# New SBUF offsets for the scratch buffers of the gated merge ahead of the output projection

A Trainium2 kernel in raw Bass, reviewed for correctness before it was run.

## The reference

~~~python
import math
import jax, jax.numpy as jnp
from jax import lax
import numpy as np
D_MODEL = 1024
BATCH = 1
SEQ = 512
DEPTH = 1
CHUNK = 64
N_MEM = 256
EPS = 1e-6
A_HEADS = 4
A_QK_DIM = 64
A_V_DIM = 2 * A_QK_DIM
A_WIDTH = A_HEADS * A_V_DIM
Q_BLOCK = 128
REL_BUCKETS = 32
REL_MAX_DIST = 128
B_HEADS = 4
B_K_DIM = 128
B_V_DIM = 128
B_WIDTH = B_HEADS * B_V_DIM
CONV_WIDTH = 4
X_HEADS = 4
X_HEAD_DIM = D_MODEL // X_HEADS
N_EXPERTS = 32
TOP_K = 4
D_FF = 1024
SWIGLU_LIMIT = 7.0
SWIGLU_ALPHA = 1.702
MOE_BLOCK = 128
IN_SPLIT_SIZES = (
    A_HEADS * 2 * A_QK_DIM,
    A_HEADS * 2 * A_QK_DIM,
    A_WIDTH,
    B_HEADS * B_K_DIM,
    B_HEADS * B_K_DIM,
    B_WIDTH,
    B_WIDTH,
    B_HEADS,
    B_HEADS,
    D_MODEL,
    D_MODEL,
)
IN_COLS = 512 + 512 + 512 + 512 + 512 + 512 + 512 + 4 + 4 + 1024 + 1024
kernel_name = "hybrid_diffattn_gdn_moe_block"
def rmsnorm(x, g):
    xf = x.astype(jnp.float32)
    y = xf * lax.rsqrt(jnp.mean(xf * xf, axis=-1, keepdims=True) + EPS)
    return (y * g.astype(jnp.float32)).astype(x.dtype)
def l2norm(t):
    return t * lax.rsqrt(jnp.sum(t * t, axis=-1, keepdims=True) + EPS)
def split_in(proj):
    idx = [int(i) for i in np.cumsum(IN_SPLIT_SIZES)[:-1]]
    return jnp.split(proj, idx, axis=-1)
def t5_bucket(rel):
    half = REL_BUCKETS // 2
    max_exact = half // 2
    ret = jnp.where(rel > 0, half, 0)
    n = jnp.abs(rel)
    large = max_exact + (jnp.log(jnp.maximum(n, 1).astype(jnp.float32) / max_exact)
                         / math.log(REL_MAX_DIST / max_exact) * (half - max_exact)).astype(jnp.int32)
    large = jnp.minimum(large, half - 1)
    return ret + jnp.where(n < max_exact, n, large)
def diff_attention(qa, ka, va, rel_bias, lam):
    B_, S_ = qa.shape[0], qa.shape[1]
    q = qa.reshape(B_, S_, A_HEADS, 2, A_QK_DIM)
    k = ka.reshape(B_, S_, A_HEADS, 2, A_QK_DIM)
    v = va.reshape(B_, S_, A_HEADS, A_V_DIM)
    nqb = S_ // Q_BLOCK
    qblocks = q.reshape(B_, nqb, Q_BLOCK, A_HEADS, 2, A_QK_DIM).swapaxes(0, 1)
    k_pos = jnp.arange(S_, dtype=jnp.int32)
    k_chunk = k_pos // CHUNK
    scale = A_QK_DIM ** -0.5
    def block(args):
        qb, bi = args
        q_pos = bi * Q_BLOCK + jnp.arange(Q_BLOCK, dtype=jnp.int32)
        logits = jnp.einsum('bqhmd,bkhmd->bhmqk', qb, k).astype(jnp.float32) * scale
        bias = rel_bias[t5_bucket(k_pos[None, :] - q_pos[:, None])].astype(jnp.float32)
        logits = logits + jnp.transpose(bias, (2, 0, 1))[None, :, None]
        mask = k_chunk[None, :] <= (q_pos // CHUNK)[:, None]
        p = jax.nn.softmax(jnp.where(mask, logits, -jnp.inf), axis=-1)
        pd = p[:, :, 0] - lam * p[:, :, 1]
        return jnp.einsum('bhqk,bkhd->bqhd', pd.astype(v.dtype), v)
    o = lax.map(block, (qblocks, jnp.arange(nqb, dtype=jnp.int32)))
    return o.swapaxes(0, 1).reshape(B_, S_, A_HEADS, A_V_DIM)
def causal_conv(x, w):
    return lax.conv_general_dilated(
        x, w[:, None, :].astype(x.dtype), window_strides=(1,), padding=[(CONV_WIDTH - 1, 0)],
        dimension_numbers=('NWC', 'WIO', 'NWC'), feature_group_count=x.shape[-1])
def chunk_gated_delta_rule(q, k, v, g, beta):
    B_, S_, H, dk = q.shape
    dv = v.shape[-1]
    N = S_ // CHUNK
    def chunks(t):
        return t.reshape(B_, N, CHUNK, H, -1).transpose(0, 3, 1, 2, 4)
    q = chunks(q) * (dk ** -0.5)
    k = chunks(k)
    v = chunks(v)
    g = g.reshape(B_, N, CHUNK, H).transpose(0, 3, 1, 2)
    beta = beta.reshape(B_, N, CHUNK, H).transpose(0, 3, 1, 2)
    gc = jnp.cumsum(g, axis=-1)
    kb = k * beta[..., None]
    vb = v * beta[..., None]
    idx = jnp.arange(CHUNK)
    incl = idx[:, None] >= idx[None, :]
    strict = idx[:, None] > idx[None, :]
    decay = jnp.exp(jnp.where(incl, gc[..., :, None] - gc[..., None, :], -jnp.inf))
    L = jnp.einsum('bhnid,bhnjd->bhnij', kb, k) * jnp.where(strict, decay, 0.0)
    tri = jnp.eye(CHUNK, dtype=jnp.float32) + L
    rhs = jnp.concatenate([vb, kb * jnp.exp(gc)[..., None]], axis=-1)
    sol = lax.linalg.triangular_solve(tri, rhs, left_side=True, lower=True)
    u, w = sol[..., :dv], sol[..., dv:]
    qk = jnp.einsum('bhnid,bhnjd->bhnij', q, k) * decay
    q_dec = q * jnp.exp(gc)[..., None]
    g_last = gc[..., -1]
    k_dec = k * jnp.exp(g_last[..., None] - gc)[..., None]
    def step(S, xs):
        u_i, w_i, qk_i, qd_i, kd_i, gl_i = xs
        v_new = u_i - jnp.einsum('bhcd,bhde->bhce', w_i, S)
        o = jnp.einsum('bhcd,bhde->bhce', qd_i, S) + jnp.einsum('bhij,bhje->bhie', qk_i, v_new)
        S = S * jnp.exp(gl_i)[..., None, None] + jnp.einsum('bhcd,bhce->bhde', kd_i, v_new)
        return S, o
    xs = tuple(jnp.moveaxis(t, 2, 0) for t in (u, w, qk, q_dec, k_dec, g_last))
    S0 = jnp.zeros((B_, H, dk, dv), jnp.float32)
    _, o = lax.scan(step, S0, xs)
    return o.transpose(1, 0, 3, 2, 4).reshape(B_, S_, H, dv)
def cross_attention(h, m, w_q, w_kv, w_o):
    B_, S_ = h.shape[0], h.shape[1]
    q = (h @ w_q).reshape(B_, S_, X_HEADS, X_HEAD_DIM)
    kv = m @ w_kv
    k = kv[..., :D_MODEL].reshape(B_, m.shape[1], X_HEADS, X_HEAD_DIM)
    v = kv[..., D_MODEL:].reshape(B_, m.shape[1], X_HEADS, X_HEAD_DIM)
    logits = jnp.einsum('bqhd,bkhd->bhqk', q, k).astype(jnp.float32) * (X_HEAD_DIM ** -0.5)
    p = jax.nn.softmax(logits, axis=-1).astype(v.dtype)
    o = jnp.einsum('bhqk,bkhd->bqhd', p, v).reshape(B_, S_, D_MODEL)
    return o @ w_o
def moe(h, w_router, b_router, w_mlp1, b_mlp1, w_mlp2, b_mlp2):
    B_, S_, D = h.shape
    T = B_ * S_
    A = T * TOP_K
    hf = h.reshape(T, D)
    logits = (hf @ w_router + b_router).astype(jnp.float32)
    top_val, top_idx = lax.top_k(logits, TOP_K)
    wts = jax.nn.softmax(top_val, axis=-1)
    e_flat = top_idx.reshape(A).astype(jnp.int32)
    tok_flat = jnp.repeat(jnp.arange(T, dtype=jnp.int32), TOP_K)
    w_flat = wts.reshape(A)
    order = jnp.argsort(e_flat, stable=True)
    se, st, sw = e_flat[order], tok_flat[order], w_flat[order]
    counts = jnp.zeros((N_EXPERTS,), jnp.int32).at[e_flat].add(1)
    start = jnp.cumsum(counts) - counts
    nblk = (counts + MOE_BLOCK - 1) // MOE_BLOCK
    blk_end = jnp.cumsum(nblk)
    blk_start = blk_end - nblk
    dest = blk_start[se] * MOE_BLOCK + (jnp.arange(A, dtype=jnp.int32) - start[se])
    NB = A // MOE_BLOCK + N_EXPERTS
    P = NB * MOE_BLOCK
    row_tok = jnp.full((P,), T, jnp.int32).at[dest].set(st)
    block_e = jnp.minimum(jnp.searchsorted(blk_end, jnp.arange(NB, dtype=jnp.int32), side='right'),
                          N_EXPERTS - 1).astype(jnp.int32)
    xs = jnp.concatenate([hf, jnp.zeros((1, D), hf.dtype)], axis=0)[row_tok].reshape(NB, MOE_BLOCK, D)
    def expert_block(args):
        xb, e = args
        hid = xb @ w_mlp1[e] + b_mlp1[e]
        glu = jnp.minimum(hid[:, :D_FF], SWIGLU_LIMIT)
        lin = jnp.clip(hid[:, D_FF:], -SWIGLU_LIMIT, SWIGLU_LIMIT)
        act = glu * jax.nn.sigmoid(SWIGLU_ALPHA * glu) * (lin + 1.0)
        return act @ w_mlp2[e] + b_mlp2[e]
    ys = lax.map(expert_block, (xs, block_e)).reshape(P, D)
    contrib = ys[dest] * sw[:, None].astype(ys.dtype)
    y = jnp.zeros((T, D), ys.dtype).at[st].add(contrib)
    return y.reshape(B_, S_, D).astype(h.dtype)
def setup_inputs(seed: int = 0) -> dict:
    key = jax.random.key(seed)
    ks = jax.random.split(key, 32)
    f32 = jnp.float32
    def nrm(k, shape, scale):
        return jax.random.normal(k, shape, f32) * scale
    def gain(k, shape):
        return 1.0 + 0.02 * jax.random.normal(k, shape, f32)
    L, D, E, F = DEPTH, D_MODEL, N_EXPERTS, D_FF
    dt = jnp.exp(jax.random.uniform(ks[10], (L, B_HEADS), f32, math.log(1e-3), math.log(1e-1)))
    return {
        "x": nrm(ks[0], (BATCH, SEQ, D), 1.0),
        "mem": nrm(ks[1], (BATCH, N_MEM, D), 1.0),
        "g_mix": gain(ks[2], (L, D)),
        "w_in": nrm(ks[3], (L, D, IN_COLS), D ** -0.5),
        "rel_bias": nrm(ks[4], (REL_BUCKETS, A_HEADS), 0.5),
        "lambda_q1": nrm(ks[5], (L, A_QK_DIM), 0.1),
        "lambda_k1": nrm(ks[6], (L, A_QK_DIM), 0.1),
        "lambda_q2": nrm(ks[7], (L, A_QK_DIM), 0.1),
        "lambda_k2": nrm(ks[8], (L, A_QK_DIM), 0.1),
        "g_subln": gain(ks[9], (L, A_V_DIM)),
        "conv_w": nrm(ks[11], (L, CONV_WIDTH, 2 * B_HEADS * B_K_DIM + B_WIDTH), CONV_WIDTH ** -0.5),
        "a_log": jnp.log(jax.random.uniform(ks[12], (L, B_HEADS), f32, 1.0, 16.0)),
        "dt_bias": dt + jnp.log(-jnp.expm1(-dt)),
        "g_out_b": gain(ks[13], (L, B_V_DIM)),
        "w_up_a": nrm(ks[14], (L, A_WIDTH, D), A_WIDTH ** -0.5),
        "w_up_b": nrm(ks[15], (L, B_WIDTH, D), B_WIDTH ** -0.5),
        "w_out": nrm(ks[16], (L, D, D), D ** -0.5),
        "g_xattn": gain(ks[17], (L, D)),
        "g_mem": gain(ks[18], (L, D)),
        "w_q_x": nrm(ks[19], (L, D, D), D ** -0.5),
        "w_kv_x": nrm(ks[20], (L, D, 2 * D), D ** -0.5),
        "w_o_x": nrm(ks[21], (L, D, D), D ** -0.5),
        "g_moe": gain(ks[22], (L, D)),
        "w_router": nrm(ks[23], (L, D, E), D ** -0.5),
        "b_router": nrm(ks[24], (L, E), 0.01),
        "w_mlp1": nrm(ks[25], (L, E, D, 2 * F), D ** -0.5),
        "b_mlp1": nrm(ks[26], (L, E, 2 * F), 0.01),
        "w_mlp2": nrm(ks[27], (L, E, F, D), F ** -0.5),
        "b_mlp2": nrm(ks[28], (L, E, D), 0.01),
        "g_final": gain(ks[29], (D,)),
    }
def reference(x, mem, g_mix, w_in, rel_bias, lambda_q1, lambda_k1, lambda_q2, lambda_k2, g_subln,
              conv_w, a_log, dt_bias, g_out_b, w_up_a, w_up_b, w_out, g_xattn, g_mem, w_q_x, w_kv_x,
              w_o_x, g_moe, w_router, b_router, w_mlp1, b_mlp1, w_mlp2, b_mlp2, g_final):
    B_, S_ = x.shape[0], x.shape[1]
    f32 = jnp.float32
    for l in range(DEPTH):
        lambda_init = 0.8 - 0.6 * math.exp(-0.3 * l)
        h = rmsnorm(x, g_mix[l])
        qa, ka, va, qb, kb, vb, zb, ab, bb, gate_a, gate_b = split_in(h @ w_in[l])
        lam = (jnp.exp(jnp.sum(lambda_q1[l].astype(f32) * lambda_k1[l].astype(f32)))
               - jnp.exp(jnp.sum(lambda_q2[l].astype(f32) * lambda_k2[l].astype(f32))) + lambda_init)
        oa = diff_attention(qa, ka, va, rel_bias, lam)
        oa = (rmsnorm(oa, g_subln[l]) * (1.0 - lambda_init)).reshape(B_, S_, A_WIDTH)
        qkv = jax.nn.silu(causal_conv(jnp.concatenate([qb, kb, vb], axis=-1), conv_w[l]))
        qc = qkv[..., :B_HEADS * B_K_DIM].reshape(B_, S_, B_HEADS, B_K_DIM).astype(f32)
        kc = qkv[..., B_HEADS * B_K_DIM:2 * B_HEADS * B_K_DIM].reshape(B_, S_, B_HEADS, B_K_DIM).astype(f32)
        vc = qkv[..., 2 * B_HEADS * B_K_DIM:].reshape(B_, S_, B_HEADS, B_V_DIM).astype(f32)
        beta = jax.nn.sigmoid(bb.astype(f32))
        g = -jnp.exp(a_log[l].astype(f32)) * jax.nn.softplus(ab.astype(f32) + dt_bias[l].astype(f32))
        ob = chunk_gated_delta_rule(l2norm(qc), l2norm(kc), vc, g, beta).astype(x.dtype)
        ob = (rmsnorm(ob, g_out_b[l]) * jax.nn.silu(zb.reshape(B_, S_, B_HEADS, B_V_DIM))).reshape(B_, S_, B_WIDTH)
        merged = jax.nn.sigmoid(gate_a) * (oa @ w_up_a[l]) + jax.nn.sigmoid(gate_b) * (ob @ w_up_b[l])
        x = x + merged @ w_out[l]
        x = x + cross_attention(rmsnorm(x, g_xattn[l]), rmsnorm(mem, g_mem[l]), w_q_x[l], w_kv_x[l], w_o_x[l])
        x = x + moe(rmsnorm(x, g_moe[l]), w_router[l], b_router[l], w_mlp1[l], b_mlp1[l], w_mlp2[l], b_mlp2[l])
    return rmsnorm(x, g_final)
_drawn_inputs = setup_inputs
def setup_inputs(seed=0):
    import zlib
    import numpy as np
    out = dict(_drawn_inputs(seed))
    spreads = {}
    factors = {'lambda_q1': 36.076,
     'g_xattn': 4.15,
     'g_mem': 3.785,
     'b_mlp1': 32.964,
     'b_mlp2': 37.603,
     'g_final': 8.599,
     'g_moe': 4.141,
     'b_router': 5.578}
    for name, (base, spread) in spreads.items():
        noise = np.random.default_rng([zlib.crc32(name.encode()), seed]).standard_normal(out[name].shape)
        drawn = base * np.exp(spread * noise) if base else spread * noise
        out[name] = __import__('jax').numpy.asarray(drawn.astype(out[name].dtype))
    for name, factor in factors.items():
        out[name] = (out[name] * factor).astype(out[name].dtype)
    return out
~~~

## The kernel before

This version read memory that it had not written, or went out of bounds:

~~~text
RuntimeError: Attempt to read data for sbuf tensor VX_166 (id: 123) accessed memory that's potentially conflicting with
  - msum_f_167 (line 220, 
~~~

Parts that the change does not touch are left out, as marked.

~~~python
import math
from contextlib import ExitStack
import numpy as np
import concourse.bass as bass
from concourse import mybir
P = 128
F32 = mybir.dt.float32
BF16 = mybir.dt.bfloat16
I32 = mybir.dt.int32
U32 = mybir.dt.uint32
F32R = mybir.dt.float32r
ALU = mybir.AluOpType
ACT = mybir.ActivationFunctionType
AX = mybir.AxisListType
KB = 1024
D = 1024
S = 512
C = S // P
K = D // P
H = 4
MEM = 256
CHUNK = 64
NCH = S // CHUNK
E = 32
TOPK = 4
FF = 1024
REL = 32
EPS = 1e-6
LIMIT, ALPHA = 7.0, 1.702
LAMBDA_INIT = 0.8 - 0.6 * math.exp(0.0)
A_SCALE = 64 ** -0.5
B_SCALE = 128 ** -0.5
X_SCALE = 256 ** -0.5
NEG = -1e30
MAXBLK = E + S * TOPK // P
EMPTY = 65536.0
RELW = 640
UNITS_BLK = 12
UNIT = 4 * 512
HI_RING = 6
# ... lines 41 to 45 left out
QA, KA, VA, QB, KBC, VB, ZB = (i * 512 for i in range(7))
AB = 3584
GA = 3592
GB = GA + D
(C_ID, C_U, C_LST, C_BLK, C_M1, C_M2, C_M4, C_M8, C_M16, C_M32, C_ONES, C_TRI, C_IOTA) = (i * P for i in range(13))
V_MIX, V_X, V_MEM, V_MOE, V_CONV, V_SUB, V_OUT = 0, 8, 16, 24, 32, 80, 81
# ... lines 52 to 75 left out
LEVELS = ((2, C_M2), (4, C_M4), (8, C_M8), (16, C_M16), (32, C_M32))
UNITS = [(qt, h) for qt in range(C) for h in range(H)]
# ... lines 78 to 89 left out
STEPS = trunk_schedule()
# ... lines 91 to 124 left out
            t.add("F", (v, c), "act")
            if c >= 1:
                if v < len(LEVELS) - 1:
                    t.add("Pm", (v, c - 1), "dve")
                t.add("Qm", (v, c - 1), "dve")
        if v < len(LEVELS) - 1:
            t.add("Pm", (v, C - 1), "dve")
        t.add("Qm", (v, C - 1), "dve")
    for c in range(C):
        t.add("wT", c, "act")
        t.add("u", c, "dve")
    for kind, i in STEPS:
        if kind == "score":
            t.add("s0", i, "dve")
            t.add("s1", i, "dve")
        elif kind == "turn":
            t.add("pT", i, "act")
        elif kind == "value":
            t.add("oa", i, "act")
        else:
            if i > 0:
                t.add("ws", i, "dve")
            t.add("ob", i, "act")
            if i < NCH - 1:
                t.add("st", i, "dve")
    for c in range(C):
        t.add("z", c, "act")
    for h in range(H):
        t.add("oaT", h, "act")
    for k in range(K):
        t.add("mT", k, "dve")
    for h in range(H):
        t.add("obT", h, "act")
    for j in range(K):
        t.add("kx", j, "act")
    for i in range(4):
        t.add("vx", i, "act")
    for half in range(2):
        for n, by in (("ga", "act"), ("upa", "dve"), ("gb", "act"), ("upb", "dve")):
            for j in range(4):
                t.add(n, (half, j), by)
    for half in range(2):
        for c in range(C):
            t.add("wo", (half, c), "dve")
    for k in range(K):
        t.add("h2T", k, "dve")
    for j in range(K):
        t.add("qx", j, "act")
    for h in range(H + 1):
        if h < H:
            for c in range(C):
                t.add("xs", (h, c), "act")
        if h >= 1:
            for m in range(2):
                t.add("xp", (h - 1, m), "act")
            for m in range(2):
                t.add("xo", (h - 1, m), "dve")
    for half in range(2):
        for c in range(C):
            t.add("wx", (half, c), "dve")
    for k in range(K):
        t.add("h3T", k, "act")
    t.add("log", 0, "dve")
    t.add("rank", 0, "dve")
    t.add("obl", 0, "dve")
    t.add("tab", 0, "dve")
    t.add("eid", 0, "dve")
    return t
TILES = plan_tiles()
def weight_blocks():
    b = [("in", QA, ("qa", 3)), ("in", KA, ("ka", 3)), ("in", VA, ("va", 3)),
         ("in", QB, ("cv", 3)), ("in", KBC, ("cv", 7)), ("in", VB, ("cv", 11)), ("in", ZB, ("z", 3)),
         ("kv", 0, ("kx", 3)), ("kv", 512, ("kx", 7)), ("kv", 1024, ("vx", 1)), ("kv", 1536, ("vx", 3))]
    for half in range(2):
        b += [("in", GA + 512 * half, ("ga", (half, 3))), ("upa", 512 * half, ("upa", (half, 3))),
              ("in", GB + 512 * half, ("gb", (half, 3))), ("upb", 512 * half, ("upb", (half, 3)))]
    for half in range(2):
        b.append(("out", 512 * half, ("wo", (half, 3))))
    for half in range(2):
        b.append(("qx", 512 * half, ("qx", 4 * half + 3)))
    for half in range(2):
        b.append(("ox", 512 * half, ("wx", (half, C - 1))))
    return b
BLOCKS = weight_blocks()
BLOCK_OF = {last: n for n, (_, _, last) in enumerate(BLOCKS)}
NSLOT = 2
SPLIT = [n for n, (_, _, last) in enumerate(BLOCKS) if last[0] in ("kx", "vx", "ga", "gb", "wo", "qx", "wx")]
def build(nc, A, out):
    scratch = lambda name, shape: nc.dram_tensor(name, shape, F32, kind="Internal").ap()
    bias_dram = scratch("bias_lines", [H, P, RELW])
    xn_dram = scratch("normed_tokens", [S, D])
    y_dram = scratch("expert_rows", [S * TOPK, D])
    base = 16512
    MOEBUF, XOFF, RING = 7968, 32544, 48992
    def at(name, off, shape, dt=F32):
        return nc.alloc_sbuf_tensor_at(name, [P] + shape, dt, offset=base + off)
    ident = at("ident", 0, [P])
    o = 512
    rows_in = at("rows_in", o, [MAXBLK], U32)
    rows_out = at("rows_out", o + 192, [MAXBLK], U32)
    blk_onehot = at("blk_onehot", o + 384, [MAXBLK], BF16)
    blk_expert = at("blk_expert", o + 480, [MAXBLK], I32)
    n_blocks = at("n_blocks", o + 672, [1], I32)
    top_w = at("top_w", o + 704, [C * TOPK])
    cur_in = at("cur_in", o + 800, [1], U32)
    cur_out = at("cur_out", o + 832, [1], U32)
    fin_ss = at("fin_ss", o + 864, [C])
    fin_r = at("fin_r", o + 896, [C])
    bias_parts = at("bias_parts", 1824, [2 * FF + D], BF16)
    xg = at("xg", MOEBUF, [D])
    yrow = at("yrow", MOEBUF + 4 * KB, [D])
    e_glu = at("e_glu", MOEBUF + 16 * KB, [512])
    e_sig = at("e_sig", MOEBUF + 18 * KB, [512])
    e_lin = at("e_lin", MOEBUF + 20 * KB, [512])
    e_act = at("e_act", MOEBUF + 22 * KB, [512])
    X = at("X", XOFF, [C, D])
    w_land = [at(f"w_land{u}", RING + u * 8 * KB, [UNIT]) for u in range(UNITS_BLK)]
    w_lo = [at(f"w_lo{u}", RING + u * 8 * KB, [UNIT], F32R) for u in range(UNITS_BLK)]
    w_hi = at("w_hi", RING + 96 * KB, [HI_RING, UNIT], F32R)
    xgT_hi = at("xgT_hi", RING + 144 * KB, [K, P], F32R)
    xgT_lo = at("xgT_lo", RING + 148 * KB, [K, P], F32R)
    actT_hi = at("actT_hi", RING + 152 * KB, [K, P], F32R)
    actT_lo = at("actT_lo", RING + 156 * KB, [K, P], F32R)
    tri = at("tri", 1824, [10 * P])
    lowb = MOEBUF
    bias_t = at("bias_t", lowb, [H, 512])
    s_buf = [at("s_buf0", lowb + 8 * KB, [2, 512]), at("s_buf1", RING + 80 * KB, [2, 512])]
    pT = [at("pT0", lowb + 12 * KB, [4, P]), at("pT1", RING + 84 * KB, [4, P])]
    Fbuf = at("Fbuf", lowb + 14 * KB, [2, 512])
    state = at("state", lowb + 14 * KB, [2, H, P])
    state_d = at("state_d", lowb + 18 * KB, [H, P])
    cst = at("cst", lowb + 20 * KB, [3 * P])
    o = lowb + 20 * KB + 1536
    vrow = at("vrow", o, [P])
    vcol = at("vcol", o + 512, [82])
    small = [o + 1024 - 8 + 8]
    def tiny(name, shape, dt=F32):
        n = int(np.prod(shape)) * 4
        n = (n + 31) // 32 * 32
        t = at(name, small[0], shape, dt)
        small[0] += n
        assert small[0] <= XOFF, name
        return t
    g_raw = tiny("g_raw", [C, 2 * H])
    beta = tiny("beta", [C, H])
    g_log = tiny("g_log", [C, H])
    gtmp = tiny("gtmp", [C, H])
    gcs = tiny("gcs", [4, C, H])
    e_gc = tiny("e_gc", [C, H])
    e_tail = tiny("e_tail", [C, H])
    e_last = tiny("e_last", [2, C, H])
    R = RING
    hT = at("hT", R, [K, S])
    qaT = at("qaT", R + 16 * KB, [H, S])
    kaT = at("kaT", R + 24 * KB, [H, S])
    va = at("va", R + 32 * KB, [C, 512])
    G0 = R + 40 * KB
    Kk = at("Kk", G0, [C, H, P])
    KBG = at("KBG", G0 + 8 * KB, [C, H, P])
    V = at("V", G0 + 16 * KB, [C, H, P])
    Q = at("Q", G0 + 24 * KB, [C, H, P])
    KT = at("KT", G0 + 32 * KB, [H, S])
    QT = at("QT", G0 + 40 * KB, [H, S])
    QDT = at("QDT", G0 + 48 * KB, [H, S])
    DEC = at("DEC", G0 + 56 * KB, [C, H, P])
    DECT = at("DECT", G0 + 64 * KB, [C, H, P])
    OA = at("OA", R + 112 * KB, [C, H, P])
    OAT = at("OAT", R + 120 * KB, [H, S])
    tw_hi = [at("tw_hi0", lowb + 8 * KB, [4, 512], F32R), at("tw_hi1", R + 112 * KB, [4, 512], F32R)]
    wslot_lo = [at(f"wslot_lo{i}", R + (128 + 16 * i) * KB, [K, 512], F32R) for i in range(NSLOT)]
    hT_hi = [at("hT_hi0", R + 32 * KB, [4, S], F32R), at("hT_hi1", lowb, [4, S], F32R)]
    hT_lo = at("hT_lo", R, [K, S], F32R)
    mT_hi = at("mT_hi", G0 + 8 * KB, [K, MEM], F32R)
    mT_lo = at("mT_lo", G0, [K, MEM], F32R)
    MT_hi = at("MT_hi", G0, [K, S], F32R)
    MT_lo = at("MT_lo", R + 16 * KB, [K, S], F32R)
    H2_hi = at("H2_hi", R, [K, S], F32R)
    H2_lo = at("H2_lo", G0, [K, S], F32R)
    OX_hi = at("OX_hi", G0, [K, S], F32R)
    OX_lo = at("OX_lo", R, [K, S], F32R)
    wslot = [at(f"wslot{i}", R + (128 + 16 * i) * KB, [K, 512]) for i in range(NSLOT)]
    w_ab = at("w_ab", R + 112 * KB, [K, 2 * H])
    lam_in = at("lam_in", R + 113 * KB, [8])
    bias_w = at("bias_w", R + 113 * KB + 64, [H])
    rel_oh = at("rel_oh", R + 114 * KB, [RELW])
    bias_l = at("bias_l", G0 + 32 * KB, [H, RELW])
    al_bc = at("al_bc", R + 119 * KB + 768, [2 * H])
    conv = at("conv", G0 + 56 * KB, [2, 512])
    convs = at("convs", G0 + 60 * KB, [2, 512])
    sqb = at("sqb", G0 + 64 * KB, [C * H, P])
    Dm = at("Dm", G0 + 32 * KB, [C, H, P])
    DmT = at("DmT", G0 + 40 * KB, [C, H, P])
    WT = at("WT", G0 + 8 * KB, [C, H, P])
    Ub = V
    OB = at("OB", G0 + 56 * KB, [C, H, P])
    Z = at("Z", G0 + 32 * KB, [C, H, P])
    OBT = at("OBT", G0 + 40 * KB, [H, S])
    M = at("M", G0, [2, D])
    KX = at("KX", G0 + 48 * KB, [K, MEM])
    VX = at("VX", G0 + 64 * KB, [2, D])
    msum_f = at("msum_f", G0 + 60 * KB, [4, 512])
    SG = at("SG", G0 + 16 * KB, [4, 512])
    SG2 = at("SG2", G0 + 24 * KB, [4, 512])
    mtmp = at("mtmp", G0 + 56 * KB, [512])
    HN = at("HN", G0 + 16 * KB, [C, D])
    H2T = at("H2T", R, [K, S])
    QX = at("QX", R + 16 * KB, [K, S])
    PT = at("PT", R + 32 * KB, [2, 2, 512])
    EP = at("EP", G0 + 56 * KB, [2, C, MEM])
    g_moe_row = at("g_moe_row", R + 108 * KB, [D])
    w_r = at("w_r", lowb + 4 * KB, [K, E])
    b_r = at("b_r", lowb + 5 * KB, [E])
    logits = at("logits", lowb + 5 * KB + 128, [C, E])
    r0 = lowb + 5 * KB + 640
    top8 = at("top8", r0, [C, 8])
    top8i = at("top8i", r0 + 128, [C, 8], U32)
    topf = at("topf", r0 + 256, [C, TOPK])
    tsum = at("tsum", r0 + 320, [C])
    rk = at("rk", r0 + 384, [C * TOPK])
    osel = at("osel", r0 + 448, [C * TOPK])
    jb = at("jb", r0 + 512, [C * TOPK])
    slot = at("slot", r0 + 576, [C * TOPK])
    blk = at("blk", r0 + 640, [C * TOPK])
    rt1 = at("rt1", r0 + 704, [C * TOPK])
    aid1 = at("aid1", r0 + 768, [C * TOPK])
    cnt = at("cnt", r0 + 832, [E])
    extra = at("extra", r0 + 960, [E])
    oend = at("oend", r0 + 1088, [3, E])
    ostart = at("ostart", r0 + 1472, [3, E])
    ocol = at("ocol", r0 + 1856, [2])
    ecol = at("ecol", r0 + 1888, [1])
    aid_in = at("aid_in", r0 + 1920, [C * TOPK])
    ext1 = at("ext1", r0 + 1984, [E])
    hot = at("hot", R + 144 * KB, [C * TOPK, E])
    msums = at("msums", R + 146 * KB, [2 * C + 1, E])
    msum = msums[:, C:2 * C, :]
    hprod = at("hprod", R + 148 * KB, [C * TOPK, E])
    ranks = at("ranks", R + 150 * KB, [C, E])
    slot_hot = at("slot_hot", R + 128 * KB, [C * TOPK, P])
    blk_hot = at("blk_hot", R + 136 * KB, [C * TOPK, MAXBLK])
    oh_f = at("oh_f", R + 152 * KB, [MAXBLK])
    tabf = at("tabf", R + 152 * KB + 256, [MAXBLK])
    tabz = at("tabz", R + 152 * KB + 512, [MAXBLK])
    b_rows = at("b_rows", G0 + 56 * KB, [2 * FF + D])
    b_hi = at("b_hi", R + 72 * KB, [3 * D], BF16)
    b_mid = at("b_mid", R + 78 * KB, [3 * D], BF16)
    yk = at("yk", RING, [C, TOPK, D])
    g_fin = at("g_fin", RING + 64 * KB, [D])
    fin_sq = at("fin_sq", RING + 68 * KB, [D])
    n_ss, n_rst = tiny("n_ss", [16]), tiny("n_rst", [16])
    a_mx, a_sum, a_rs = tiny("a_mx", [2]), tiny("a_sum", [2]), tiny("a_rs", [2])
    x_mx, x_sum = tiny("x_mx", [8]), tiny("x_sum", [8])
    lam_e, lam = tiny("lam_e", [2]), tiny("lam", [1])
    with ExitStack() as ctx:
        sem = lambda n: ctx.enter_context(nc.semaphore(n))
        bank = [ctx.enter_context(nc.psum_tensor(f"bank{i}", [P, 512], F32)) for i in range(8)]
        filled = sem("psum_filled")
        freed = {"act": sem("read_out_by_scalar"), "dve": sem("read_out_by_vector")}
        ld_const, ld_x, ld_vec, ld_misc = sem("ld_const"), sem("ld_x"), sem("ld_vec"), sem("ld_misc")
        ld_w = [sem(f"ld_weights{i}") for i in range(NSLOT)]
        tw_hi_set, tw_lo_set, tw_used = sem("trunk_high_part_set"), sem("trunk_low_part_set"), sem("trunk_half_block_used")
        h_high, h_low, mT_high, h2_high = sem("h_high_part_set"), sem("h_low_part_set"), sem("mem_high_part_set"), sem("h2_high_part_set")
        merged_low = sem("merged_parts_set")
        v_step, a_step = sem("vector_step"), sem("scalar_step")
        lam_prod, bline_out, bias_ld = sem("lam_prod"), sem("bias_line_out"), sem("bias_loaded")
        sq_done, var_done, rstd_done = sem("squares_summed"), sem("variance_ready"), sem("rstd_ready")
        normed = sem("normed_rows_ready")
        silu_done = sem("silu_ready")
        g_pre, g_ready, g_cum, g_exp = sem("gate_logit_ready"), sem("softplus_ready"), sem("gate_sums_ready"), sem("gate_exp_ready")
        qn_done, qd_done, kv_done = sem("q_normed"), sem("q_decayed"), sem("k_v_scaled")
        dec_in, dec_exp, L_done = sem("decay_exponent"), sem("decay_ready"), sem("L_ready")
        q_used = sem("masked_L_ready")
        inv_done = sem("inverse_updated")
        s_in, s_exp, s_prob = sem("scores_ready"), sem("score_exp"), sem("probs_ready")
        x_again, mem_ld = sem("ld_x_again"), sem("ld_mem")
        x_max, x_exp, x_prob = sem("x_max_ready"), sem("x_exp_ready"), sem("x_probs_ready")
        xn_out = sem("normed_tokens_out")
        ld_route, ld_gm = sem("ld_router"), sem("ld_g_moe")
        r_step, w_exp = sem("routing_ready"), sem("expert_weight_exp")
        row_order = sem("row_moves_issued")
        pool_step, e_fin = sem("rows_cleared"), sem("expert_row_added")
        ld_b = sem("ld_expert_biases")
        b_ready = sem("bias_parts_ready")
        hot_ready = sem("slot_onehots_ready")
        tab_ready = sem("tables_ready")
        ld_u = [sem(f"ld_unit{u}") for u in range(UNITS_BLK)]
        hi_set, lo_set = sem("unit_high_part_set"), sem("unit_low_part_set")
        used = sem("units_used")
        idx_set, gath, turned = sem("row_numbers_set"), sem("rows_gathered"), sem("rows_turned")
        xgT_h, xgT_set = sem("token_columns_high"), sem("token_columns_set")
        glu_c, sig_c, act_c = sem("glu_ready"), sem("sigmoid_ready"), sem("act_ready")
        actT_p, actT_h, actT_c = sem("act_turned"), sem("act_columns_high"), sem("act_columns_set")
        hid_read, lin_c = sem("hidden_read_out"), sem("linear_ready")
        y_set, scat = sem("y_rows_set"), sem("rows_scattered")
        e_step = sem("expert_vector_step")
        ld_g, fin_sq_s, fin_var, fin_rs, fin_out, out_done = sem("ld_final_gain"), sem("final_squares"), sem("final_variance"), sem("final_rstd"), sem("final_rows"), sem("out_done")
        def wait_filled(eng, name, i):
            eng.wait_ge(filled, TILES.at[name, i][0] + 1)
        def wait_read(eng, name, i):
            _, by, nth = TILES.at[name, i]
            eng.wait_ge(freed[by], nth + 1)
        def after(last):
            return BLOCK_OF[last] + 1
        def wait_tw_slot(eng, n, part):
            i = SPLIT.index(n)
            if i > 0:
                if part == 0:
                    eng.wait_ge(tw_used, i)
                else:
                    wait_filled(eng, *BLOCKS[SPLIT[i - 1]][2])
            elif part == 0:
                wait_filled(eng, "ob", NCH - 1)
                wait_filled(eng, "oa", len(UNITS) - 1)
            else:
                wait_filled(eng, "oaT", H - 1)
        def tile_of(name, i):
            return bank[TILES.at[name, i][0] % 8]
        def wait_for(eng, s, value):
            if not (isinstance(value, int) and value <= 0):
                eng.wait_ge(s, value)
        def every_block(eng, body):
            nb = eng.value_load(n_blocks[0:1, 0:1], min_val=E, max_val=MAXBLK - 1)
            body(0)
            with eng.Fori(1, nb) as b:
                body(b)
            return nb
        def bc(ap, m):
            return ap.unsqueeze(2).to_broadcast([ap.shape[0], ap.shape[1], m])
        ld_fin = [sem(f"ld_rows{c}") for c in range(C)]
        block = ctx.enter_context(nc.Block())
        @block.sync
        def _(sp):
            sp.dma_start(vrow[0:82, :], A["vectors"]).then_inc(ld_vec, 16)
            sp.dma_start(ident[:, :], A["consts"][:, C_ID:C_ID + P]).then_inc(ld_const, 16)
            for c in range(C):
                sp.dma_start(X[:, c, :], A["x"][c * P:(c + 1) * P, :]).then_inc(ld_x, 16)
            sp.dma_start(tri[:, 0:9 * P], A["consts"][:, C_U:C_ONES]).then_inc(ld_const, 16)
            sp.dma_start(cst[:, :], A["consts"][:, C_ONES:C_IOTA + P]).then_inc(ld_const, 16)
            sp.dma_start(lam_in[0:64, 0:4], A["lambdas"]).then_inc(ld_misc, 16)
            sp.dma_start(bias_w[0:REL, :], A["rel_bias"]).then_inc(ld_misc, 16)
            sp.dma_start(rel_oh[0:REL, :], A["onehot"]).then_inc(ld_misc, 16)
            sp.dma_start(w_ab[:, :, :], A["w_in"][:, AB:AB + 2 * H].rearrange("(k p) n -> p k n", p=P)).then_inc(ld_misc, 16)
            sp.dma_start(al_bc[:, 0:H], A["a_log"].to_broadcast([P, H])).then_inc(ld_misc, 16)
            sp.dma_start(al_bc[:, H:2 * H], A["dt_bias"].to_broadcast([P, H])).then_inc(ld_misc, 16)
            src = {"in": A["w_in"], "kv": A["w_kv_x"], "upa": A["w_up_a"], "upb": A["w_up_b"],
                   "out": A["w_out"], "qx": A["w_q_x"], "ox": A["w_o_x"]}
            for n, (name, col, _) in enumerate(BLOCKS):
                if n >= NSLOT:
                    wait_filled(sp, *BLOCKS[n - NSLOT][2])
                w = src[name][:, col:col + 512].rearrange("(k p) n -> p k n", p=P)
                sp.dma_start(wslot[n % NSLOT][:, 0:w.shape[1], :], w).then_inc(ld_w[n % NSLOT], 16)
                if n == 2:
                    wait_read(sp, "bv", H)
                    sp.dma_start(bias_dram.rearrange("h q x -> q h x"), bias_l[:, :, :]).then_inc(bline_out, 16)
                    sp.wait_ge(bline_out, 16)
                    for h in range(H):
                        line = bass.AP(tensor=bias_dram.tensor, offset=h * P * RELW + P - 1, ap=[[RELW - 1, P], [1, 512]])
                        sp.dma_start(bias_t[:, h, :], line).then_inc(bias_ld, 16)
                    wait_filled(sp, "hT", K - 1)
                    sp.dma_start(X[:, :, :], A["x"].rearrange("(c p) d -> p c d", p=P)).then_inc(x_again, 16)
                if n == 6:
                    wait_filled(sp, "ob", NCH - 1)
                    sp.dma_start(M[:, :, :], A["mem"].rearrange("(c p) d -> p c d", p=P)).then_inc(mem_ld, 16)
            wait_filled(sp, "gb", (1, 3))
            sp.dma_start(w_r[:, :, :], A["w_router"].rearrange("(k p) n -> p k n", p=P)).then_inc(ld_route, 16)
            sp.dma_start(b_r[:, :], A["b_router"].to_broadcast([P, E])).then_inc(ld_route, 16)
            sp.dma_start(ecol[0:E, :], A["ecol"]).then_inc(ld_route, 16)
            sp.dma_start(aid_in[:, :], A["assign"]).then_inc(ld_route, 16)
            wait_filled(sp, "xo", (H - 1, 1))
            wait_filled(sp, "xp", (H - 1, 1))
            for part in range(3):
                rows = slice(part * E, (part + 1) * E)
                sp.dma_start(b_rows[rows, 0:2 * FF], A["b_mlp1"]).then_inc(ld_b, 16)
                sp.dma_start(b_rows[rows, 2 * FF:], A["b_mlp2"]).then_inc(ld_b, 16)
            sp.dma_start(g_moe_row[:, :], A["g_moe"].to_broadcast([P, D])).then_inc(ld_gm, 16)
            def load_unit(e, b, u):
                w, _, k, col = unit_place(u)
                rows = (A["w_mlp1"], A["w_mlp2"])[w][bass.ds(e, 1)].rearrange("a (k p) n -> p (a k) n", p=P)
                wait_for(sp, used, b * UNITS_BLK + u + 1 - UNITS_BLK)
                sp.dma_start(w_land[u][:, :].rearrange("p (k n) -> p k n", k=4), rows[:, k:k + 4, col:col + 512]).then_inc(ld_u[u], 16)
            for u in (2, 3, 4, 11):
                load_unit(0, 0, u)
            sp.wait_ge(b_ready, 1)
            for u in (9, 10):
                load_unit(0, 0, u)
            wait_filled(sp, "wx", (1, C - 1))
            for u in (5, 6):
                load_unit(0, 0, u)
            sp.wait_ge(normed, C + 3 + C + C)
            sp.dma_start(xn_dram.rearrange("(c p) d -> p c d", p=P), HN[:, :, :]).then_inc(xn_out, 16)
            wait_filled(sp, "log", 0)
            for u in (0, 1):
                load_unit(0, 0, u)
            sp.wait_ge(xn_out, 16)
            for u in (7, 8):
                load_unit(0, 0, u)
            sp.wait_ge(tab_ready, 4)
            def load_units(b):
                e = sp.value_load(blk_expert[0:1, bass.ds(b, 1)], min_val=0, max_val=E - 1)
                for u in range(UNITS_BLK):
                    load_unit(e, b, u)
            nb = sp.value_load(n_blocks[0:1, 0:1], min_val=E, max_val=MAXBLK - 1)
            with sp.Fori(1, nb) as b:
                load_units(b)
# ... lines 529 to 1075 left out
        def _(dve):
# ... lines 1077 to 1283 left out
            for half in range(2):
                around(("ga", (half, 3)), lambda: None)
                tw_low(after(("upa", (half, 3))), 0)
                for j in range(4):
                    wait_filled(dve, "upa", (half, j))
                    wait_read(dve, "ga", (half, j))
                    tt(msum_f[:, j, :], SG[:, j, :], tile_of("upa", (half, j))[:, :], ALU.mult, freed["dve"])
                tw_low(after(("upa", (half, 3))), 1)
                around(("gb", (half, 3)), lambda: None)
                tw_low(after(("upb", (half, 3))), 0)
                for j in range(4):
                    k = half * 4 + j
                    wait_filled(dve, "upb", (half, j))
                    wait_read(dve, "gb", (half, j))
                    tt(mtmp[:, :], SG2[:, j, :], tile_of("upb", (half, j))[:, :], ALU.mult, freed["dve"])
                    tt(msum_f[:, j, :], msum_f[:, j, :], mtmp[:, :], ALU.add)
                    op(nc.vector.tensor_copy(MT_hi[:, k, :], msum_f[:, j, :]))
                    tt(MT_lo[:, k, :], msum_f[:, j, :], MT_hi[:, k, :].bitcast(F32), ALU.subtract, merged_low)
                tw_low(after(("upb", (half, 3))), 1)
            dve.wait_ge(x_again, 16)
# ... lines 1304 to 1524 left out
def kernel(**inputs):
# ... lines 1526 to 1545 left out
    A = {n[3:-5]: nc.dram_tensor(n, a.shape, _mybir.dt.from_np(a.dtype), kind="ExternalInput").ap() for n, a in arrays.items()}
    out = nc.dram_tensor("out_0_dram", (S, D), F32, kind="ExternalOutput").ap()
# ... lines 1548 to 1551 left out
~~~

## The change

The gated merge multiplies each sigmoid gate by its up-projection, sums the two branches in fp32, and splits the sum into a high and a low F32R part for the output projection. The change moves the fp32 sum `msum_f` down by 4 KB, so that it sits between the cross-attention keys `KX` and values `VX`, which must survive until cross-attention. The one-tile product buffer `mtmp` gives up that place and moves to the low region, over the delta-rule state that is no longer needed.

~~~diff
--- before.py
+++ after.py
@@ -321,12 +321,12 @@
     OBT = at("OBT", G0 + 40 * KB, [H, S])
     M = at("M", G0, [2, D])
     KX = at("KX", G0 + 48 * KB, [K, MEM])
     VX = at("VX", G0 + 64 * KB, [2, D])
-    msum_f = at("msum_f", G0 + 60 * KB, [4, 512])
+    msum_f = at("msum_f", G0 + 56 * KB, [4, 512])
     SG = at("SG", G0 + 16 * KB, [4, 512])
     SG2 = at("SG2", G0 + 24 * KB, [4, 512])
-    mtmp = at("mtmp", G0 + 56 * KB, [512])
+    mtmp = at("mtmp", lowb + 16 * KB, [512])
     HN = at("HN", G0 + 16 * KB, [C, D])
     H2T = at("H2T", R, [K, S])
     QX = at("QX", R + 16 * KB, [K, S])
     PT = at("PT", R + 32 * KB, [2, 2, 512])
~~~

## The check

The check is the build for the chip, then a run in the instruction-level simulator with its race detector on. The run must end, and the outputs must be finite and agree with the reference within bounds. The ways it can end:

A. it passes
B. a data race: two accesses to the same memory (SBUF, PSUM or DRAM) that nothing orders, a PSUM bank conflict among them
C. a semaphore race: a wait that different increments can meet, or an increment or clear that is not ordered with a wait and can change what the wait sees
D. deadlock or hang: instructions wait on each other for ever, whether the build finds the cycle, the simulator stops, or the run times out
E. NaN or inf turns up in an output or on the way
F. wrong values: finite, but they differ from the reference by more than the check allows
G. a read of memory that was never written or still holds another tile's data, or an access out of bounds
H. the build refuses the kernel: no space, an operand or instruction that the hardware rules do not allow, or a check of the builder such as low-precision accumulation
I. the chip stops the program with an error

## The review, before the run

Only two base addresses change, so the questions are which bytes the buffers now cover and what is alive there.

**`msum_f`.** `[4, 512]` fp32 is 8 KB, so it covers G0+56..64 KB.
- `KX` is 8·256·4 = 8 KB at G0+48..56 and ends where `msum_f` starts.
- `VX` is 8 KB at G0+64..72 and starts where `msum_f` ends. The old range, 60..68, overwrote the first 4 KB of `VX`, which matches the reported error.
- `OB` occupies exactly 56..64. Its last readers are the `obT` transposes. The first `msum_f` write follows `wait_filled(dve, "upa", (half, j))`. In the plan, `obT` precedes `kx`, `vx`, `ga` and `upa`, and `filled` counts in PE order, so the transposes are finished. The old buffers already covered three quarters of `OB` under the same ordering.
- `DEC` and `conv` at the same address belong to the delta-rule preparation and are older still.
- `EP` also takes 56..64, but is written only after `xs` is filled. That lies behind `h2T`, `wo` and the merged parts, so every `msum_f` read is over.
- `b_rows` (56..68) loads only after `wait_filled(sp, "xo", (H - 1, 1))`.

**`mtmp`.** 2 KB at lowb+16..18 KB.
- `tw_hi[0]` is 8 KB at lowb+8..16. It is live during the merge, and it ends exactly at `mtmp`.
- `hT_hi[1]` is lowb+0..8, `state_d` is 18..20 and `cst` starts at 20. None of them touches `mtmp`.
- `state` is `[2, H, P]`, 4 KB at 14..18, so `mtmp` covers `state[1]`. The scan's PE reads end with `ob` for chunk 7. The first `mtmp` write waits for `upb (0,0)`, which is later in PE order. The last `st` evacuation is on Vector itself; the queue alone does not order the `mtmp` write after it, so this rests on the waits in the hidden lines.
- `Fbuf` predates the state. `e_glu` (16..18) belongs to the expert phase, and routing depends on the complete trunk.
- The byte address is 16512 + 7968 + 16384 = 40864, a multiple of 4.

**Gate buffers across the two halves.** One half is 16 tiles, so a bank returns after 8. `upb (0,j)` reuses the bank of `upa (0,j)` and cannot fill until Vector has read it together with `SG`. Hence `ga (1,j)` comes after all half-0 reads of `SG`. Likewise `upa (1,j)` reuses the bank of `upb (0,j)`, which protects `SG2`.

**Merged parts.** `MT_hi` at G0+0..16 covers `mT_hi` and `mT_lo`, which `kx` and `vx` have consumed. `MT_lo` at R+16..32 covers the dead `qaT` and `kaT`. `merged_low` gets 8 increments over two halves. The change alters no count.

**Same-engine order.** The product into `mtmp` and the following add form a Vector read-after-write. The Trainium skill's VectorE page says the pipeline drain alone does not make that safe. The helpers `op` and `tt` are not shown, so their waits cannot be read. Their calls are unchanged, and the earlier run evidently went beyond the merge to the read of `VX`.

**Numerics.** The fp32 sum is formed before splitting and the remainder is taken against the rounded high part. Addresses do not alter the arithmetic.

**Least trusted place.** It is the part past the old stopping point: the `xo` results, the split `wx` product, routing and the experts. The failed run does not vouch for it. The visible reuse there is guarded:
- Units 2, 3, 4 and 11 wait for `xo` and `xp`, units 9 and 10 for `b_ready`, and units 5 and 6 for `wx`.
- Units 0 and 1 wait for `log`, and units 7 and 8 for `xn_out`.
- `OX_hi` and `OX_lo` replace `H2_lo` and `H2_hi` only after `qx`.

A wrong top-4 choice or a race in the hidden lines remains possible, but nothing visible points to one.

Chances: A 0.76, B 0.06, C 0.02, D 0.02, E 0.01, F 0.07, G 0.04, H 0.01, I 0.01

Forecast: A.

## The result

The version passed the check.

## Why

The two versions differ only in two base addresses, and the tool message names the pair that mattered: `VX_166` was read where its memory conflicted with `msum_f_167`. The old `msum_f` ran over G0+60..68 KB and `VX` over 64..72 KB, so half of `msum_f` lay on the first 4 KB of `VX`. `VX` is filled before the merge and read after it, so in this order of work no wait could have helped. With the new places the check passes.

**The sum buffer.** `msum_f = at("msum_f", G0 + 56 * KB, [4, 512])` is 8 KB and ends at 64, where `VX` begins. `KX`, 8·256·4 bytes from G0+48, ends at 56. The slot is exact, with no spare bytes on either side. A start one KB higher or lower would have put `msum_f` on `VX` or on `KX`, both needed by cross-attention (not run).

**The earlier owner of that slot.** `OB` holds the same 8 KB. Its transposes `obT` precede `kx`, `vx`, `ga` and `upa` in the plan, and Vector writes `msum_f` only after `wait_filled(dve, "upa", (half, j))`. Had `msum_f` been written before the `obT` transposes, the branch output would have been lost.

**The later owners.** `EP` takes 56..64 KB once the `xs` scores exist. Those come after `wo`, which needs the merged parts counted by `merged_low` on the last read of `msum_f`. `b_rows` is loaded after `wait_filled(sp, "xo", (H - 1, 1))`. `w_hi`, at `RING + 96 * KB`, starts on the same byte as the new `msum_f`, because G0 is RING + 40 KB. It belongs to the experts, whose weight loads SP issues after the same wait; the lines that write it are left out.

**The product buffer.** Moving `msum_f` alone would have laid it over the old `mtmp` at G0+56. The product for j = 0 would then have replaced `msum_f[:, 0, :]` before the add read it (not run). `mtmp` therefore had to move as well.

At lowb+16..18 KB it sits between `tw_hi[0]`, which ends at 16 and is in use during the merge, and `state_d`, which starts at 18. It covers `state[1]`. The PE's last use of the state is `ob` for the last chunk, and the first write of `mtmp` waits for `upb`, later in the plan. Two KB lower, `mtmp` would have overwritten part of the high weight half-block during the merge (not run).

**The two halves.** In the lines shown, Vector alone writes and reads `msum_f` and `mtmp`, so the second half's writes follow the first half's reads in one queue; the queue alone does not order them, and that rests on the waits inside `op` and `tt`. `SG` and `SG2` are rewritten by Scalar only for gate tiles that lie behind the reuse of the `upa` and `upb` banks. The change touches neither buffer.

**Not settled.** The earlier message is cut off, so it may have listed further conflicts; the pass shows that the check found none in this run. The PE program and the bodies of `op` and `tt` are left out, so the bank waits and any waits inside those helpers cannot be quoted. No run moves one buffer without the other, so the need for the `mtmp` move rests on the addresses. One passing run does not show how close the result is to the bounds or how close the routing logits came to a tie.

## On a chip

The pass covers the build and a simulated run, and no chip run is shown. The Trainium skill's ScalarE page gives `exp` a budget of 400 ULP and advises measuring where more is needed; whether the simulator reproduces that error is not shown, and a close top-4 choice in the router could depend on it.

## The review in hindsight

The forecast was right. The step that decided it was to turn both new addresses into byte ranges and list the tensors on them and beside them: `KX` ending and `VX` starting exactly at the edges of `msum_f`, and `tw_hi[0]` ending and `state_d` starting exactly at the edges of `mtmp`. The owners listed were then tied to a wait or to the order of the phases, and the tool message was explained by the 4 KB overlap. The list had two gaps: `w_hi`, written as `RING + 96 * KB`, also starts at G0+56 KB and was not named, and neither was `convs`, at G0+60..64 KB.

There is also a flaw of form. "`upb (0,j)` reuses the bank of `upa (0,j)` and cannot fill until Vector has read it" takes for granted that the PE waits on `freed` before it reuses a bank, and the PE lines are left out. The sentence about `OX_hi` and `OX_lo` likewise names no line. Both concern code that the change leaves alone, and the pass bears them out for this run.

It was sound to say that the failed run does not vouch for anything after its stopping point and to keep some chance on F there.

## What to carry to other kernels

When a hand-placed buffer is moved, write out its new byte range and list every tensor that shares any of it, whichever base name its offset is written with, along with the last use of the earlier owner and the first write of the later one. If two long-lived tensors flank the slot, compare the end addresses exactly, since a data conflict between tensors that are alive together cannot be cured by a wait. Check also the buffer that held the new place before: it may have to move too, and then needs the same list. A run that stopped early says nothing about reuse after the point where it stopped.
